# A change to a kernel

A Trainium2 kernel in raw Bass. Each change is traced through the code before it is run; then its result is given, and at the end why.

## The inputs

From the reference program:

~~~python
D_MODEL = 2048
BATCH = 1
SEQ = 256
DEPTH = 1
D_CONV = 512
N_CONV_GROUPS = 4
D_ATT = 1024
N_HEADS = 8
HEAD_DIM = 128
D_CFM = 512
N_CFM_GROUPS = 4
D_MIX = D_CONV + D_ATT + D_CFM
D_IN = 3 * D_CONV + 3 * D_ATT + 2 * D_CFM
SHORT_CONV_W = 3
CFM_CONV_W = 31
MOBA_BLOCK = 256
MOBA_TOPK = 3
Q_CHUNK = 64
N_GROUPS = 4
EXPERTS_PER_GROUP = 8
N_EXPERTS = N_GROUPS * EXPERTS_PER_GROUP
TOPK_IN_GROUP = 2
D_EXPERT = 512
ROW_BLOCK = 128
EPS = 1e-6
NEG = -1e30
kernel_name = 'hymba_parallel_conv_moba_conformer_hmoe'
_drawn_inputs = setup_inputs
def setup_inputs(seed: int = 0) -> dict:
    key = jax.random.key(seed)
    ks = jax.random.split(key, 20)
    L, D = DEPTH, D_MODEL
    def nrm(k, shape, scale):
        return jax.random.normal(k, shape, jnp.float32) * scale
    return {
        'x': nrm(ks[0], (BATCH, SEQ, D), 1.0),
        'norm1_g': 1.0 + nrm(ks[1], (L, D), 0.01),
        'w_in': nrm(ks[2], (L, D, D_IN), D ** -0.5),
        'conv_a_w': nrm(ks[3], (L, SHORT_CONV_W, D_CONV), SHORT_CONV_W ** -0.5),
        'conv_c_w': nrm(ks[4], (L, CFM_CONV_W, D_CFM), CFM_CONV_W ** -0.5),
        'conv_c_b': nrm(ks[5], (L, D_CFM), 0.01),
        'ln_c_g': 1.0 + nrm(ks[6], (L, D_CFM), 0.01),
        'ln_c_b': nrm(ks[7], (L, D_CFM), 0.01),
        'w_out': nrm(ks[8], (L, D_MIX, D), D_MIX ** -0.5),
        'norm2_g': 1.0 + nrm(ks[9], (L, D), 0.01),
        'router_g_w': nrm(ks[10], (L, D, N_GROUPS), D ** -0.5),
        'router_g_b': nrm(ks[11], (L, N_GROUPS), 0.01),
        'router_e_w': nrm(ks[12], (L, D, N_EXPERTS), D ** -0.5),
        'router_e_b': nrm(ks[13], (L, N_EXPERTS), 0.01),
        'w_gate': nrm(ks[14], (L, N_EXPERTS, D, D_EXPERT), D ** -0.5),
        'w_up': nrm(ks[15], (L, N_EXPERTS, D, D_EXPERT), D ** -0.5),
        'w_down': nrm(ks[16], (L, N_EXPERTS, D_EXPERT, D), D_EXPERT ** -0.5),
        'final_g': 1.0 + nrm(ks[17], (D,), 0.01),
    }
def setup_inputs(seed=0):
    import zlib
    import numpy as np
    out = dict(_drawn_inputs(seed))
    spreads = {}
    factors = {'norm1_g': 2.909,
     'conv_c_b': 3.441,
     'ln_c_g': 14.004,
     'ln_c_b': 49.054,
     'norm2_g': 3.218,
     'router_g_b': 8.883,
     'router_e_b': 19.693,
     'final_g': 180.779}
    for name, (base, spread) in spreads.items():
        noise = np.random.default_rng([zlib.crc32(name.encode()), seed]).standard_normal(out[name].shape)
        drawn = base * np.exp(spread * noise) if base else spread * noise
        out[name] = __import__('jax').numpy.asarray(drawn.astype(out[name].dtype))
    for name, factor in factors.items():
        out[name] = (out[name] * factor).astype(out[name].dtype)
    return out
~~~

## The kernel

This version passes the check below. Parts that the changes do not touch are left out, as marked.

~~~python
from contextlib import ExitStack
import concourse.bass as bass
from concourse import mybir
ALU = mybir.AluOpType
ACT = mybir.ActivationFunctionType
AX = mybir.AxisListType
F32 = mybir.dt.float32
F32R = mybir.dt.float32r
BF16 = mybir.dt.bfloat16
I32 = mybir.dt.int32
U32 = mybir.dt.uint32
P = 128
S = 256
T = S // P
D = 2048
C = D // P
NB = 512
# ... lines 18 to 24 left out
W_ROWS = 64
OVER = SLOTS // W_ROWS - 1
HD = D // 2
EPS = 1e-6
STAGES = 4
CM = C // STAGES
PARTS = 3
CW = C * NB // STAGES
# ... lines 33 to 40 left out
BLOCKS = D // NB
PIECES = 6
RING = 9
EARLY = 7
FIRST_LOADS = EARLY + 1
# ... lines 46 to 51 left out
PIECE = C * NB // 2
PART = PIECE // 2
# ... lines 54 to 63 left out
R_LG, R_LB = R_CB + 1, R_CB + 2
N_PAR = R_LB + 1
def hybrid_moe_program(nc, a, out):
    with ExitStack() as ctx:
        def sb(name, shape, dt=F32):
            return ctx.enter_context(nc.sbuf_tensor(name, shape, dt))
        def sem(name):
            return ctx.enter_context(nc.semaphore(name))
        x_tok = sb("x_tok", [P, T, D])
        with ExitStack() as early:
            bias_d = early.enter_context(nc.sbuf_tensor("bias_d", [P, 3 * P], F32))
            rstdT = early.enter_context(nc.sbuf_tensor("rstdT", [P, S], F32))
            parT = early.enter_context(nc.sbuf_tensor("parT", [P, J, N_PAR], F32))
# ... lines 77 to 84 left out
        with ExitStack() as early:
            h_both = early.enter_context(nc.sbuf_tensor("h_both", [P, C * 2 * S], F32R))
            stage = [early.enter_context(nc.sbuf_tensor(f"stage{m}", [P, CW], F32)) for m in range(STAGES)]
            w_hi = [early.enter_context(nc.sbuf_tensor(f"w_hi{i}", [P, CW], F32R)) for i in range(PARTS)]
            w_lo = [early.enter_context(nc.sbuf_tensor(f"w_lo{i}", [P, CW], F32R)) for i in range(PARTS)]
# ... lines 90 to 102 left out
        def u3(at, a_, b_, pat="p (a b) -> p a b"):
            return zone_u[:, at:at + a_ * b_].rearrange(pat, a=a_)
        hT_hi, hT_lo = (h_both[:, :].rearrange("p (c z s) -> p z c s", c=C, z=2)[:, z] for z in range(2))
        h_tok = u3(0, T, D)
        h_tok_c = zone_u[:, 0:T * D].rearrange("p (t k c) -> p t c k", t=T, c=C)
        x_tok_c = x_tok[:, :, :].rearrange("p t (k c) -> p t c k", c=C)
        x_split = x_parts[:, :].rearrange("p (q z t c k) -> p z t q c k", q=QUARTERS, z=2, t=T, c=CM)
        par = zone_u[0:N_PAR, T * D:T * D + NB]
        rg = zone_u[:, T * D + NB:T * D + NB + C * GROUPS]
        re = zone_u[:, T * D + 2 * NB:T * D + 2 * NB + C * E]
# ... lines 113 to 128 left out
        y_rows = sb("y_rows", [P, HD])
        ident = sb("ident", [P, P])
        warm = sb("warm", [1, 1])
        ones = sb("ones", [P, P])
        before = sb("before", [P, P])
        g1 = sb("g1", [P, C])
# ... lines 135 to 144 left out
        sq_parts = sb("sq_parts", [P, T, BLOCKS])
# ... lines 146 to 155 left out
        sq_final = sb("sq_final", [P, T, D // NB])
# ... lines 157 to 168 left out
        final_w = ring[FINAL_SLOT][:, 0:D]
        sorted_rows = sb("sorted_rows", [P, (C + 1) * SLOTS])
        x_sorted = sorted_rows[:, 0:C * SLOTS].rearrange("p (c n) -> p c n", c=C)
        x_sorted_pad = sorted_rows[:, C * SLOTS:C * SLOTS + P]
        lent_piece = sorted_rows[:, PIECE:2 * PIECE]
        yT_hi, yT_lo = (z[:, :].rearrange("p (c s) -> p c s", c=C) for z in (y_hi, y_lo))
        def x_of(z, t, c):
            return x_split[:, z, t, c // CM, c % CM, :]
        def x_block(z, t, b):
            return x_split[:, z, t, :, :, b * NB // C:(b + 1) * NB // C]
        def x_rows(t, b):
            return x_tok[:, t, b * NB:(b + 1) * NB].rearrange("p (k q c) -> p q c k", q=QUARTERS, c=CM)
        bank = [ctx.enter_context(nc.psum_tensor(f"bank{i}", [P, NB], F32)) for i in range(8)]
        x_loaded = [[sem(f"x_loaded{t}_{h}") for h in range(2)] for t in range(T)]
        w_early = sem("w_early")
# ... lines 184 to 189 stand in the diff
        router_loaded = sem("router_loaded")
        w_loaded = [sem(f"w_loaded{m}") for m in range(STAGES)]
        hi_made = sem("hi_made")
        lo_made = sem("lo_made")
        used = sem("used")
        consts = sem("consts")
        pads = sem("pads")
# ... lines 197 to 218 left out
        sum_sq = sem("sum_sq")
        sq_made = sem("sq_made")
        warm_set = sem("warm_set")
        mean_sq = sem("mean_sq")
        root = sem("root")
        h_ready = sem("h_ready")
        turned = sem("turned")
        short_tap = sem("short_tap")
        turned_dve = sem("turned_dve")
        turned_act = sem("turned_act")
# ... lines 229 to 291 left out
        SS, MS, RT_, RSTD = col(0, 2), col(2, 2), col(4, 2), col(6, 2)
        NMAX, ESUM, ERCP, MAX = (small[:, 8 * i:8 * i + 8] for i in range(1, 5))
# ... lines 294 to 308 left out
        def expert_pieces(e):
            gate, up, down = (a[n][0][bass.ds(e, 1)].rearrange("e (p x) n -> p (e x n)", p=P)
                              for n in ("w_gate", "w_up", "w_down"))
            half = [slice(h * PIECE, (h + 1) * PIECE) for h in range(2)]
            return [w[:, at] for at in half for w in (gate, up)] + [down[:, at] for at in half]
        HALF = (slice(0, PART), slice(PART, PIECE))
        def piece_at(e, k):
# ... lines 316 to 319 left out
            turn, at = divmod(n - FIRST_LOADS, RING)
# ... lines 321 to 324 left out
        def load(sp, b, chunks, first=0):
            for m, src in list(enumerate(chunks))[first:]:
                if not (isinstance(b, int) and b == 0):
                    sp.wait_ge(lo_made, chunk(4 * b + (m - 4)))
# ... lines 329 to 331 left out
                sp.dma_start(dst, src).then_inc(w_loaded[m], 16)
        def split_hi(act, b, br, m):
            act.wait_ge(w_loaded[m], b * 16 + 16)
            if not (isinstance(b, int) and 4 * b + m < PARTS):
                act.wait_ge(used, chunk(4 * b + (m - PARTS)))
            nc.scalar.activation(w_hi[(br + m) % PARTS][:, :], stage[m][:, :], ACT.Copy).then_inc(hi_made, 1)
        def split_lo(dve, b, br, m):
            i = (br + m) % PARTS
            dve.wait_ge(hi_made, chunk(4 * b + m))
            nc.vector.tensor_tensor(w_lo[i][:, :], stage[m][:, :], w_hi[i][:, :].bitcast(F32),
                                    ALU.subtract).then_inc(lo_made, 1)
# ... lines 343 to 351 left out
        def _(sp):
            for t in range(T):
                for h in range(2):
                    at = slice(h * HD, (h + 1) * HD)
                    sp.dma_start(x_tok[:, t, at], a["x"][0, t * P:(t + 1) * P, at]).then_inc(x_loaded[t][h], 16)
            sp.dma_start(g1[:, :], a["norm1_g"][0].rearrange("(p c) -> p c", c=C)).then_inc(g1_loaded, 16)
            chunks = columns(w_in, FIRST_BLOCKS[0])
            for c in range(0, CM, 2):
                sp.dma_start(stage[0][:, c * NB:(c + 2) * NB].rearrange("p (c n) -> p c n", c=2),
                             chunks[0][:, c:c + 2, :]).then_inc(w_loaded[0] if c else w_early, 16)
# ... lines 362 to 390 left out
            sp.wait_ge(lo_made, chunk(LAST_OUT + 1))
            load_piece(slot_of(0, up_last), first[up_last])
            sp.wait_ge(lo_made, chunk(LAST_OUT + 3))
# ... lines 394 to 416 left out
            for h in range(2):
                sp.wait_ge(sorted_done, CM * (h + 1))
# ... lines 419 to 422 left out
            for h in range(2):
                sp.wait_ge(sorted_done, CM * (h + 3))
# ... lines 425 to 472 left out
            sp.dma_start(final_w, a["final_g"].rearrange("(o d) -> o d", o=1).broadcast_to([P, D])).then_inc(fg_loaded, 16)
# ... lines 474 to 481 left out
            for i, (t, at) in enumerate(FINAL_PARTS):
                sp.wait_ge(fin_ready, i + 1)
                sp.dma_start(out[t * P:(t + 1) * P, at], x_tok[:, t, at]).then_inc(stored, 16)
            sp.wait_ge(stored, 16 * len(FINAL_PARTS))
        @block.gpsimd
        def _(pool):
            step = [0]
            def link(ins):
                step[0] += 1
                ins.then_inc(pool_step, 1)
                pool.wait_ge(pool_step, step[0])
            pool.memset(warm[:, :], 1.0).then_inc(warm_set, 1)
            pool.memset(ones[:, :], 1.0).then_inc(consts, 1)
            link(pool.memset(ident[:, :], 0.0))
            pool.affine_select(out=ident[:, :], in_=ident[:, :], compare_op=ALU.not_equal, fill=1.0,
# ... lines 497 to 499 left out
            link(pool.iota(bias_d[:, P:3 * P], pattern=[[1, 2 * P]], base=-P, channel_multiplier=-1,
# ... lines 501 to 505 left out
            link(pool.memset(before[:, :], 1.0))
# ... lines 507 to 510 left out
            link(pool.tensor_copy(before_b[:, :], before[:, :]))
            pool.tensor_tensor(from_b[:, :], ones_b[:, :], before_b[:, :], ALU.subtract).then_inc(consts, 1)
            pool.iota(ramp[:, :], pattern=[[-1, E]], base=E, channel_multiplier=0,
                      allow_small_or_imprecise_dtypes=True).then_inc(consts, 1)
            pool.iota(iota_win[:, :], pattern=[[0, 2], [1, W_ROWS]], base=0, channel_multiplier=0,
                      allow_small_or_imprecise_dtypes=True)
            pool.iota(grp_of[:, :], pattern=[[1, GROUPS], [0, PER_GROUP]], base=0, channel_multiplier=0,
                      allow_small_or_imprecise_dtypes=True).then_inc(consts, 1)
# ... lines 519 to 524 stand in the diff
            pool.tensor_tensor(rw[:, :, 0:GROUPS], rg.rearrange("p (c g) -> p c g", c=C),
                               scale.broadcast_to([P, C, GROUPS]), ALU.mult).then_inc(rw_ready, 1)
            pool.tensor_tensor(rw[:, :, GW:], re.rearrange("p (c g) -> p c g", c=C),
                               scale.broadcast_to([P, C, E]), ALU.mult).then_inc(rw_ready, 1)
            pool.wait_ge(rw_ready, RW_STEPS)
            pool.wait_ge(turned, C // 2)
            pool.wait_ge(par_turned, 1)
# ... lines 532 to 534 left out
        def _(act):
            step = [0]
            def link(ins):
                step[0] += 1
                ins.then_inc(act_step, 1)
                act.wait_ge(act_step, step[0])
            act.wait_ge(warm_set, 1)
            nc.scalar.activation(warm[:, :], warm[:, :], ACT.Sqrt).then_inc(warm_set, 1)
# ... lines 543 to 549 stand in the diff
                act.wait_ge(mean_sq, t + 1)
                nc.scalar.activation(RT_[:, t:t + 1], MS[:, t:t + 1], ACT.Sqrt).then_inc(root, 1)
            def first_chunk_hi(c):
                at = slice(c * NB, (c + 1) * NB)
                nc.scalar.activation(w_hi[0][:, at], stage[0][:, at], ACT.Copy).then_inc(first_hi, 1)
            def turned_hi(ks):
                for k in ks:
                    act.wait_ge(turned, k + 1)
                    for i in range(2):
                        nc.scalar.activation(hT_hi[:, 2 * k + i, :], bank[4 + k % 4][:, i * S:(i + 1) * S], ACT.Copy,
# ... lines 560 to 576 stand in the diff
            def split_block(b, br, between):
                split_hi(act, b, br, 0)
                split_hi(act, b, br, 1)
                between()
                split_hi(act, b, br, 2)
                split_hi(act, b, br, 3)
            def nothing():
                pass
            def a_out():
                act.wait_ge(pads, 2)
                act.wait_ge(used, chunk(3))
                for j in range(J):
                    nc.scalar.activation(hcT[:, j, TAPS_C - 1:HCW], bank[j][:, S:], ACT.Copy).then_inc(proj_act, 1)
            def gate_out():
                act.wait_ge(used, chunk(7))
                for j in range(J):
                    nc.scalar.activation(tmpT[:, j, :], bank[4 + j][:, S:], ACT.Copy).then_inc(proj_act, 1)
# ... lines 594 to 596 left out
            def cg_out():
                act.wait_ge(used, chunk(11))
                for j in range(J):
                    nc.scalar.activation(zT[:, j, TAPS_A - 1:ZC], bank[j][:, S:], ACT.Copy).then_inc(proj_act, 1)
            def xv_out():
                act.wait_ge(used, chunk(15))
                for j in range(J):
                    nc.scalar.activation(xvT[:, j, :], bank[4 + j][:, S:], ACT.Copy).then_inc(proj_act, 1)
            for b, out_of_former in enumerate((a_out, gate_out, cg_out, xv_out), 1):
                split_block(b, b % 3, out_of_former)
            for m in range(PARTS):
                split_hi(act, N_FIRST, N_FIRST % 3, m)
            act.wait_ge(used, chunk(19))
            for j in range(J):
                nc.scalar.activation(bgT[:, j, :], bank[j][:, S:], ACT.Copy).then_inc(proj_act, 1)
            for j in range(J):
                act.wait_ge(y_f32, j + 1)
                nc.scalar.activation(yT_hi[:, j, :], tmpT[:, j, :], ACT.Copy).then_inc(y_hi_made, 1)
            for f in range(N_HALVES):
                b0, g = f * 3 + N_FIRST, f * HALF_HEADS
                kb, vb, nb = (N_FIRST + 1) % 3, (N_FIRST + 2) % 3, N_FIRST % 3
                split_hi(act, b0, nb, 3)
                split_hi(act, b0 + 1, kb, 0)
                split_hi(act, b0 + 1, kb, 1)
                act.wait_ge(used, chunk(4 * b0 + 3))
                for j in range(J):
                    nc.scalar.activation(qT[:, j, :], bank[4 + j][:, S:], ACT.Copy, scale=float(P) ** -0.5).then_inc(proj_act, 1)
                split_hi(act, b0 + 1, kb, 2)
                split_hi(act, b0 + 1, kb, 3)
                split_hi(act, b0 + 2, vb, 0)
                split_hi(act, b0 + 2, vb, 1)
                act.wait_ge(used, chunk(4 * b0 + 7))
                for j in range(J):
                    nc.scalar.activation(kT[:, j, :], bank[j][:, S:], ACT.Copy).then_inc(proj_act, 1)
                split_hi(act, b0 + 2, vb, 2)
# ... lines 632 to 635 left out
                split_hi(act, b0 + 2, vb, 3)
                for h in range(HALF_HEADS):
                    act.wait_ge(neg_max, g + (h + 1))
                    for lo, hi, i in ((0, P, 2 * h), (P, 3 * P, 2 * h + 1)):
                        nc.scalar.activation(logits[:, h, lo:hi], logits[:, h, lo:hi], ACT.Exp, bias=NMAX[:, i:i + 1],
                                             accum_out=ESUM[:, i:i + 1]).then_inc(exps, 1)
                split_hi(act, b0 + 3, nb, 0)
# ... lines 643 to 645 left out
                split_hi(act, b0 + 3, nb, 1)
                act.wait_ge(used, chunk(4 * b0 + 11))
                for t in range(T):
                    nc.scalar.activation(v_tok[:, t, :], bank[4 + t][:, :], ACT.Copy).then_inc(proj_act, 1)
                for h in range(HALF_HEADS):
                    act.wait_ge(probs_turned, g + (h + 1))
                    nc.scalar.activation(logits[:, h, :], bank[TURN_BANK[h]][:, 0:SOFT], ACT.Copy).then_inc(probsT_ready, 1)
                for h in range(HALF_HEADS):
                    act.wait_ge(att_out, g + (h + 1))
                    nc.scalar.activation(yT_hi[:, bass.ds(g + (J + h), 1), :].rearrange("p a s -> p (a s)"),
                                         bank[OUT_BANK[h]][:, 0:S], ACT.Copy).then_inc(y_hi_made, 1)
                split_hi(act, b0 + 3, nb, 2)
            for j in range(J):
                act.wait_ge(ln_scaled, j + 1)
                nc.scalar.activation(cvT[:, j, :], cvT[:, j, :], ACT.Silu, bias=parT[:, j, R_LB:R_LB + 1],
                                     scale=parT[:, j, R_LG:R_LG + 1]).then_inc(ln_out, 1)
            for j in range(J):
                act.wait_ge(ln_out, j + 1)
                nc.scalar.activation(yT_hi[:, 3 * J + j, :], cvT[:, j, :], ACT.Copy).then_inc(y_hi_made, 1)
            split_hi(act, OUT_BLOCK0, OUT_BLOCK0 % 3, 3)
            nc.scalar.activation(warm[:, :], warm[:, :], ACT.Sqrt)
            def squares(b, t):
# ... lines 668 to 670 left out
                nc.scalar.activation(sq_out[t], x_tok[:, t, b * NB:(b + 1) * NB],
                                     ACT.Square, accum_out=sq_parts[:, t, b:b + 1]).then_inc(sq_made, 1)
            def rows_hi(b, t):
                act.wait_ge(mixed_added, T * b + t + 1)
                nc.scalar.activation(x_block(0, t, b), x_rows(t, b), ACT.Copy).then_inc(x_hi_made, 1)
            def turned_out(b):
                act.wait_ge(x_turned, T * b + 1)
                nc.scalar.activation(xT[:, 0, :], bank[4][:, :], ACT.Copy).then_inc(xT_act, 1)
# ... lines 679 to 685 left out
            def root_of_tile(t):
                act.wait_ge(mean_sq, T + t + 1)
                nc.scalar.activation(RT_[:, t:t + 1], MS[:, t:t + 1], ACT.Sqrt).then_inc(root, 1)
# ... lines 689 to 693 left out
            nc.scalar.activation(xT[:, 1, 0:NB // 2], bank[5][:, 0:NB // 2], ACT.Copy).then_inc(xT_half, 1)
# ... lines 695 to 697 left out
            for t in range(T):
                nc.scalar.activation(gexp[:, t, :], lg[:, t, 0:GW], ACT.Exp, bias=NEG_GM[:, t:t + 1],
                                     accum_out=GSUM[:, t:t + 1]).then_inc(gates_exp, 1)
# ... lines 701 to 703 left out
            def window(t):
                first = act.value_load(start_i[0:1, bass.ds(t, 1)], min_val=0, max_val=SLOTS)
                nc.scalar.activation(win, x_sorted_from(first), ACT.Copy).then_inc(win_ready, 1)
            def silu_rows(t, at=IN_BANK):
                act.wait_ge(root_made, t + 1)
                act.wait_ge(in_used, QUARTERS * t + QUARTERS)
                nc.scalar.activation(silu_g[:, :], bank[at][0:W_ROWS, :], ACT.Silu,
                                     scale=root_row[0:W_ROWS, :]).then_inc(silu_done, 1)
            def turned_rows(t):
# ... lines 713 to 715 left out
                nc.scalar.activation(gatesT[:, :], bank[4][:, 0:T * P], ACT.Copy).then_inc(gatesT_ready, 1)
                act.wait_ge(down_used, J * t + J)
                nc.scalar.activation(y_rows[:, 0:NB], bank[4][:, :], ACT.Copy).then_inc(y_act, 1)
# ... lines 719 to 722 left out
            def sort_out(c):
                act.wait_ge(sorted_done, c + 1)
                nc.scalar.activation(x_sorted[:, c, :], bank[SORT_BANK[c % len(SORT_BANK)]][:, :], ACT.Copy,
                                     scale=g2[:, c:c + 1]).then_inc(sorted_act, 1)
# ... lines 727 to 746 left out
            def final_squares(t, i):
                n = BACK_ORDER[i]
                act.wait_ge(returned, RETURNS * (E - 1) + RETURNS // 2 + t * (D // NB) + i + 1)
                nc.scalar.activation(zone_u[:, (4 * t + n) * NB:(4 * t + n + 1) * NB], x_tok[:, t, n * NB:(n + 1) * NB],
                                     ACT.Square, accum_out=sq_final[:, t, n:n + 1]).then_inc(fin_squared, 1)
            def final_root(t):
                act.wait_ge(fin_ms, t + 1)
                nc.scalar.activation(RT_[:, t:t + 1], MS[:, t:t + 1], ACT.Sqrt).then_inc(fin_root, 1)
            for n in range(D // NB):
                final_squares(0, n)
            for n in range(D // NB):
# ... lines 758 to 761 left out
        @block.vector
        def _(dve):
            step = [0]
            def link(ins):
                step[0] += 1
                ins.then_inc(dve_step, 1)
# ... lines 768 to 796 stand in the diff
            first_chunk_lo(1)
            dve.wait_ge(hi_made, 1)
# ... lines 799 to 807 stand in the diff
            dve.wait_ge(par_turned, 1)
            V.tensor_copy(parT[:, :, :], bank[7][:, 0:J * N_PAR].rearrange("p (j n) -> p j n", j=J)).then_inc(par_ready, 1)
            def split_block(b, br, between=None):
                for m in range(STAGES):
                    split_lo(dve, b, br, m)
                    if between is not None:
                        between(m)
            def summed(n, j, at, former, scale=1.0):
                dve.wait_ge(proj_act, former + j + 1)
                V.scalar_tensor_tensor(at, bank[4 * (n % 2) + j][:, 0:S], scale, at, ALU.mult, ALU.add).then_inc(proj_sum, 1)
# ... lines 818 to 821 left out
            def gated(m):
# ... lines 823 to 833 left out
                for j in range(J):
                    V.tensor_scalar(cvT[:, j, :], hcT[:, j, 0:S], parT[:, j, R_WC:R_WC + 1],
                                    parT[:, j, R_CB:R_CB + 1], ALU.mult, ALU.add).then_inc(conv_tap, 1)
            def taps(first, last):
                with dve.Fori(first, last) as i:
                    for j in range(J):
                        dve.wait_ge(conv_tap, i * J + (j + 1 - J))
                        V.scalar_tensor_tensor(cvT[:, j, :], hcT[:, j, bass.ds(i, S)], parT[:, j, bass.ds(i + R_WC, 1)],
                                               cvT[:, j, :], ALU.mult, ALU.add).then_inc(conv_tap, 1)
# ... lines 843 to 851 left out
            def xv_out(m):
                if m == 1:
# ... lines 854 to 860 left out
                    for i in range(TAPS_A):
                        for j in range(J):
# ... lines 863 to 865 left out
                            else:
                                dve.wait_ge(short_tap, (i - 1) * J + j + 1)
                                ins = V.scalar_tensor_tensor(tmpT[:, j, :], zT[:, j, i:i + S], w, tmpT[:, j, :],
                                                             ALU.mult, ALU.add)
                            ins.then_inc(short_tap, 1)
            split_block(4, 1, xv_out)
            for m in range(PARTS):
                split_lo(dve, N_FIRST, N_FIRST % 3, m)
# ... lines 874 to 879 left out
            for j in range(J):
                dve.wait_ge(y_hi_made, j + 1)
                V.tensor_tensor(yT_lo[:, j, :], tmpT[:, j, :], yT_hi[:, j, :].bitcast(F32), ALU.subtract).then_inc(ya_ready, 1)
# ... lines 883 to 886 left out
            for f in range(N_HALVES):
# ... lines 888 to 892 left out
                for i, n in enumerate(BETWEEN):
                    if i >= 1:
                        split_lo(dve, b0 + (0 if i == 1 else 1), nb if i == 1 else kb, 3 if i == 1 else i - 2)
# ... lines 896 to 903 left out
                def biased(h):
                    dve.wait_ge(scores, g + (h + 1))
                    att(V.scalar_tensor_tensor(logits[:, h, :], bias_d[:, :], 0.5 ** (h + 1),
                                               bank[SCORE_BANK[h]][:, 0:SOFT], ALU.mult, ALU.add), 2 * h + 1)
                    V.tensor_reduce(MAX[:, 2 * h:2 * h + 1], logits[:, h, 0:P], AX.X, ALU.max)
                    att(V.tensor_reduce(MAX[:, 2 * h + 1:2 * h + 2], logits[:, h, P:SOFT], AX.X, ALU.max), 2 * h + 2)
                    V.tensor_scalar(NMAX[:, 2 * h:2 * h + 2], MAX[:, 2 * h:2 * h + 2], -1.0, None, ALU.mult).then_inc(neg_max, 1)
                def normalised(h):
                    dve.wait_ge(exps, f * (2 * HALF_HEADS) + (2 * h + 2))
                    att(V.reciprocal(ERCP[:, 2 * h:2 * h + 2], ESUM[:, 2 * h:2 * h + 2]), 2 * HALF_HEADS + h + 1)
# ... lines 914 to 916 left out
                split_lo(dve, b0 + 2, vb, 0)
                split_lo(dve, b0 + 2, vb, 1)
                for j in range(J):
                    summed(0, j, kT[:, j, :], pa + J)
                if f == N_HALVES - 1:
                    dve.wait_ge(ln_mean, 1)
                    for j in range(J):
                        V.scalar_tensor_tensor(cvT[:, j, :], bank[MEAN_BANK][:, 0:S], -1.0 / NB, cvT[:, j, :], ALU.mult,
                                               ALU.add).then_inc(ln_centred, 1)
                biased(0)
                biased(1)
                split_lo(dve, b0 + 2, vb, 2)
                if f == N_HALVES - 1:
                    dve.wait_ge(ln_var, 1)
                    V.tensor_scalar(rstdT[:, :], bank[VAR_BANK][:, 0:S], 1.0 / NB, EPS, ALU.mult, ALU.add).then_inc(ln_eps, 1)
                biased(2)
                biased(3)
                split_lo(dve, b0 + 2, vb, 3)
# ... lines 935 to 937 left out
                split_lo(dve, b0 + 3, nb, 0)
                split_lo(dve, b0 + 3, nb, 1)
                if f == N_HALVES - 1:
                    dve.wait_ge(ln_root, 1)
                    link(V.reciprocal(rstdT[:, :], rstdT[:, :]))
                    for j in range(J):
                        V.tensor_tensor(cvT[:, j, :], cvT[:, j, :], rstdT[:, :], ALU.mult).then_inc(ln_scaled, 1)
                for h in range(HALF_HEADS):
                    dve.wait_ge(y_hi_made, g + (J + h + 1))
                    at = bass.ds(g + (J + h), 1)
                    V.tensor_tensor(yT_lo[:, at, :].rearrange("p a s -> p (a s)"), bank[OUT_BANK[h]][:, 0:S],
                                    yT_hi[:, at, :].bitcast(F32).rearrange("p a s -> p (a s)"),
                                    ALU.subtract).then_inc(att_copied, 1)
                split_lo(dve, b0 + 3, nb, 2)
            for j in range(J):
                dve.wait_ge(y_hi_made, J + N_HEADS + j + 1)
                V.tensor_tensor(yT_lo[:, 3 * J + j, :], cvT[:, j, :], yT_hi[:, 3 * J + j, :].bitcast(F32),
                                ALU.subtract).then_inc(yc_ready, 1)
            split_lo(dve, OUT_BLOCK0, OUT_BLOCK0 % 3, 3)
            def add_tile(b, t):
                at = x_tok[:, t, b * NB:(b + 1) * NB]
                V.tensor_tensor(at, at, bank[MIXED_BANK[b % 2] + t][:, :], ALU.add).then_inc(mixed_added, 1)
# ... lines 960 to 966 left out
            def rows_lo(b, t):
                dve.wait_ge(x_hi_made, T * b + t + 1)
                V.tensor_tensor(x_block(1, t, b), x_rows(t, b), x_block(0, t, b).bitcast(F32),
                                ALU.subtract).then_inc(x_lo_made, 1)
# ... lines 971 to 986 left out
            def after(n):
                dve.wait_ge(route_step, n)
            LAST = BLOCKS - 1
            def mean_of_tile(t):
                after(did(V.tensor_reduce(SS[:, t:t + 1], sq_parts[:, t, :], AX.X, ALU.add)))
                V.tensor_scalar(MS[:, t:t + 1], SS[:, t:t + 1], 1.0 / D, EPS, ALU.mult, ALU.add).then_inc(mean_sq, 1)
            def root_of_tile(t):
# ... lines 994 to 1000 stand in the diff
            def group_max(t):
                return did(V.max(gmax[:, t, :], lg[:, t, 0:GW]))
            def group_index(t):
                return did(V.max_index(gidx[:, t, :], gmax[:, t, :], lg[:, t, 0:GW]))
            def other_group(t):
                return did(V.tensor_tensor(masked[:, t, :], grp_of[:, :], gidx[:, t, 0:1].broadcast_to([P, E]), ALU.not_equal))
            def mask_others(t):
                return did(V.scalar_tensor_tensor(masked[:, t, :], masked[:, t, :], MASKED, lg[:, t, GW:], ALU.mult, ALU.add))
# ... lines 1009 to 1020 left out
            last = x_tok[:, 0, LAST * NB:]
            after(did(V.scalar_tensor_tensor(sq_out[0], last, 1.0, last, ALU.mult, ALU.mult, accum_out=sq_parts[:, 0, LAST:])))
# ... lines 1023 to 1068 left out
            V.tensor_tensor(DIFF, emax[:, :, 1], emax[:, :, 0], ALU.subtract).then_inc(gates_in, 1)
            after(chosen)
            for t in range(T):
                dve.wait_ge(places_done, t + 1)
                for k in range(2):
                    n[t] = did(V.scalar_tensor_tensor(mine[:, k, t, :], iota_row[:, 0:E], choice(t, k), bank[4 + t][:, 0:E],
                                                      ALU.is_equal, ALU.mult, accum_out=SLOT[:, k * T + t:k * T + t + 1]))
# ... lines 1076 to 1078 left out
                V.scalar_tensor_tensor(pick[:, t, :], iota_row[:, :], SLOT[:, T + t:T + t + 1],
                                       pick[:, t, :].bitcast(F32), ALU.is_equal, ALU.add).then_inc(pick_ready, 1)
# ... lines 1081 to 1093 left out
            V.tensor_tensor(counts[:, 0:E], s33[:, 1:E + 1], s33[:, 0:E], ALU.subtract)
# ... lines 1095 to 1135 left out
            def made_roots(t):
                dve.wait_ge(gates_turned, t + 1)
                V.tensor_reduce(root_row[:, :], bank[4][:, 0:T * P], AX.X, ALU.add).then_inc(root_made, 1)
            def return_rows(t, h, banks):
                for i, n in enumerate(BACK_ORDER):
                    dve.wait_ge(scattered, RETURNS * t + (4 * h + i + 1))
                    at = x_tok[:, h, n * NB:(n + 1) * NB]
                    V.scalar_tensor_tensor(at, bank[banks[n]][:, :], gate_of[:, h, bass.ds(t, 1)], at, ALU.mult,
                                           ALU.add).then_inc(returned, 1)
# ... lines 1145 to 1155 left out
            def upper_rows(t):
# ... lines 1157 to 1159 left out
                V.tensor_copy(y_rows[:, NB:HD], bank[5][:, :]).then_inc(y_dve, 1)
# ... lines 1161 to 1165 left out
            a1 = did(V.tensor_scalar(SHARE2, Q2, 1.0, None, ALU.add))
# ... lines 1167 to 1169 left out
            a1 = did(V.reciprocal(SHARE1, SHARE2))
            after(a1)
            a1 = did(V.tensor_tensor(SHARE1, SHARE1, RT_, ALU.mult))
# ... lines 1173 to 1177 left out
            link(V.tensor_copy(start, starts[:, 0:E]))
# ... lines 1179 to 1214 left out
            with dve.If(flag > 0):
                mask, now, kept = crowd_mask[:, :], crowd_now[:, :, :], crowd_kept[:, :]
                for i in range(OVER):
# ... lines 1218 to 1220 left out
                    crowd_link(V.tensor_reduce(kept, now, AX.X, ALU.add))
                    V.tensor_scalar(rank[:, :, E + i], kept, starts[:, E + i:E + i + 1], None, ALU.subtract)
                    crowd_link(V.tensor_tensor(now, gate_of[:, :, 0:E], every, ALU.mult))
                    crowd_link(V.tensor_reduce(gate_of[:, :, E + i], now, AX.X, ALU.add))
                    crowd_link(V.tensor_tensor(now, root_of[:, :, 0:E], every, ALU.mult))
                    crowd_link(V.tensor_reduce(root_of[:, :, E + i], now, AX.X, ALU.add))
# ... lines 1227 to 1234 left out
            def final_mean(t):
                dve.wait_ge(fin_squared, (D // NB) * (t + 1))
                link(V.tensor_reduce(SS[:, t:t + 1], sq_final[:, t, :], AX.X, ALU.add))
                V.tensor_scalar(MS[:, t:t + 1], SS[:, t:t + 1], 1.0 / D, EPS, ALU.mult, ALU.add).then_inc(fin_ms, 1)
            final_mean(0)
            for i, (t, at) in enumerate(FINAL_PARTS):
                if i == 1:
                    final_mean(1)
                if at.start == 0:
                    dve.wait_ge(fin_root, t + 1)
                    link(V.reciprocal(RSTD[:, t:t + 1], RT_[:, t:t + 1]))
                V.scalar_tensor_tensor(x_tok[:, t, at], x_tok[:, t, at], RSTD[:, t:t + 1], final_w[:, at],
                                       ALU.mult, ALU.mult).then_inc(fin_ready, 1)
        @block.tensor
        def _(pe):
            M = nc.tensor
            def keep(n):
                for i in range(n):
                    M.matmul(bank[0][:, 0:P], ones_b[:, :], before_b[:, :], start=True, stop=True)
            def turn(ks, t):
                for k in ks:
                    if k >= 4:
                        pe.wait_ge(turned_dve, 2 * (k - 3))
                    for i in range(2):
                        ins = M.transpose(bank[4 + k % 4][:, i * S + t * P:i * S + (t + 1) * P],
                                          h_tok_c[:, t, 2 * k + i, :], ident[:, :])
                    if t == T - 1:
                        ins.then_inc(turned, 1)
            pe.wait_ge(consts, START_CONSTS)
            keep(KEEP_START)
            pe.wait_ge(h_ready, 1)
            turn(range(4), 0)
# ... lines 1267 to 1274 stand in the diff
                pe.wait_ge(turned_dve, C)
                for j in range(J):
                    ins = M.transpose(bank[7][:, j * N_PAR:(j + 1) * N_PAR], par[:, j * P:(j + 1) * P], ident[0:N_PAR, 0:N_PAR])
                ins.then_inc(par_turned, 1)
            def parts(b, br, m):
                pe.wait_ge(lo_made, chunk(4 * b + m))
                i = (br + m) % PARTS
                return w_hi[i][:, :], w_lo[i][:, :]
            def products(dst, pairs, start, stop):
                for i, (stationary, moving) in enumerate(pairs):
                    ins = M.matmul(dst, stationary, moving, start=start and i == 0, stop=stop and i == 2)
                return ins
            def channel_pair(dst, hi, lo, c, i, j):
                at = slice(i * NB + j * P, i * NB + (j + 1) * P)
                both = h_both[:, c * 2 * S:(c + 1) * 2 * S]
                if c < C - 1:
                    M.matmul(dst[:, :], hi[:, at], both, start=(c == 0), stop=False)
                    return M.matmul(dst[:, 0:S], lo[:, at], hT_hi[:, c, :], start=False, stop=False)
                M.matmul(dst[:, 0:S], lo[:, at], hT_hi[:, c, :], start=False, stop=False)
                return M.matmul(dst[:, :], hi[:, at], both, start=False, stop=True)
            def channels(b, br, banks, before_chunk=None):
                for m in range(STAGES):
# ... lines 1297 to 1299 left out
                    for j in range(J):
                        for i in range(CM):
                            ins = channel_pair(banks[j], hi, lo, m * CM + i, i, j)
                    ins.then_inc(used, 1)
            def rows(b, br, banks, left_hi, left_lo, before_chunk=None, by_tile=None):
                for m in range(STAGES):
# ... lines 1306 to 1308 left out
                    if by_tile is None or m < STAGES - 1:
                        order = [(i, t) for i in range(CM) for t in range(T)]
                    else:
                        order = [(i, t) for t in range(T) for i in range(CM)]
                    for i, t in order:
                        c, at, tt = m * CM + i, slice(i * NB, (i + 1) * NB), slice(t * P, (t + 1) * P)
                        ins = products(banks[t][:, :], ((left_hi[:, c, tt], hi[:, at]), (left_hi[:, c, tt], lo[:, at]),
                                                        (left_lo[:, c, tt], hi[:, at])), c == 0, c == C - 1)
                        if by_tile is not None and m == STAGES - 1:
                            by_tile(i, t, ins)
# ... lines 1319 to 1325 stand in the diff
                if m == STAGES - 1:
                    turn_params()
                for i in range(CM):
# ... lines 1329 to 1339 stand in the diff
                    pe.wait_ge(par_ready, 1)
                if b in (2, 3, 4):
                    pe.wait_ge(proj_sum, J * (b - 1))
                channels(b, b % 3, bank[4 * (b % 2):4 * (b % 2) + 4])
            pe.wait_ge(proj_sum, 4 * J)
            for f in range(N_HALVES):
                b0, g, pa = f * 3 + N_FIRST, f * HALF_HEADS, f * (2 * J + T) + N_FIRST * J
# ... lines 1347 to 1351 left out
                def convolved_mean(m):
# ... lines 1353 to 1355 left out
                    for j in range(J):
                        pe.wait_ge(conv_tap, (TAPS_C - 1) * J + j + 1)
                        ins = M.matmul(bank[MEAN_BANK][:, 0:S], ones[:, :], cvT[:, j, :], start=(j == 0), stop=(j == J - 1))
                    ins.then_inc(ln_mean, 1)
                channels(b0 + 1, (N_FIRST + 1) % 3, bank[0:4], convolved_mean)
                def all_scores(m):
# ... lines 1362 to 1368 left out
                    for h in range(HALF_HEADS):
                        dst = bank[SCORE_BANK[h]]
                        M.matmul(dst[:, 0:P], qT[:, h, 0:P], kT[:, h, 0:P], start=True, stop=True)
                        M.matmul(dst[:, P:SOFT], qT[:, h, P:S], kT[:, h, :], start=True, stop=True).then_inc(scores, 1)
                    if f == N_HALVES - 1:
                        for j in range(J):
                            pe.wait_ge(ln_square, j + 1)
                            ins = M.matmul(bank[VAR_BANK][:, 0:S], ones[:, :], sqT[:, j, :], start=(j == 0), stop=(j == J - 1))
                        ins.then_inc(ln_var, 1)
                rows(b0 + 2, (N_FIRST + 2) % 3, bank[4:6], hT_hi, hT_lo, all_scores)
                if f == N_HALVES - 1:
                    pe.wait_ge(ln_eps, 1)
                for h in range(HALF_HEADS):
                    pe.wait_ge(probs_ready, g + (h + 1))
                    for i in range(3):
                        ins = M.transpose(bank[TURN_BANK[h]][:, i * P:(i + 1) * P], logits[:, h, i * P:(i + 1) * P], ident[:, :])
                    ins.then_inc(probs_turned, 1)
                pe.wait_ge(proj_act, pa + (2 * J + T))
                for h in range(HALF_HEADS):
                    pe.wait_ge(probsT_ready, g + (h + 1))
                    dst, hd = bank[OUT_BANK[h]], slice(h * P, (h + 1) * P)
                    M.matmul(dst[:, 0:P], v_tok[:, 0, hd], logits[:, h, 0:P], start=True, stop=True)
                    M.matmul(dst[:, P:S], v_tok[:, 0, hd], logits[:, h, P:2 * P], start=True, stop=False)
                    M.matmul(dst[:, P:S], v_tok[:, 1, hd], logits[:, h, 2 * P:SOFT], start=False, stop=True).then_inc(att_out, 1)
# ... lines 1393 to 1401 left out
            def turn_tile(b, t):
                x_j = x_tok[:, t, b * NB:(b + 1) * NB].rearrange("p (k j) -> p j k", j=J)
                pe.wait_ge(mixed_added, T * b + t + 1)
                for j in range(J):
                    other = b == BLOCKS - 1 and t == T - 1 and j >= 2
                    ins = M.transpose(bank[4 if other else 4 + t][:, j * P:(j + 1) * P], x_j[:, j, :], ident[:, :])
# ... lines 1408 to 1410 left out
            def score_tile(b, t):
# ... lines 1412 to 1416 left out
                for j in range(J):
                    if b == BLOCKS - 1 and t == T - 1 and j == 2:
                        pe.wait_ge(xT_dve, b + 1)
                    ins = M.matmul(bank[6 + t][:, 0:RW], xT[:, t, j * P:(j + 1) * P], rw[:, b * J + j, :],
                                   start=(b == 0 and j == 0), stop=(b == BLOCKS - 1 and j == J - 1))
                ins.then_inc(scored, 1)
            def first_tile_out(i, t, ins):
                if t == 0 and i == CM - 1:
# ... lines 1425 to 1485 left out
            def gate_up(t, q, gate, up, rows_of, into=IN_BANK, part=range(C // QUARTERS)):
                half, dst = (q % 2) * PART, bank[into]
# ... lines 1488 to 1550 left out
            def first_expert(q):
                pe.wait_ge(sorted_dve, CM // 2 * (q + 1))
                pe.wait_ge(sorted_act, CM // 2 * (q + 1))
# ... lines 1554 to 1674 left out
~~~

## The check

Each version is built for the chip and then run in the instruction-level simulator with its race detector on. The run must end, and the outputs must be finite and agree with the reference within bounds. A version can fail by a data race, a semaphore race, a deadlock, NaN or inf, wrong values, a read of memory that it has not written, or a refusal by the build. The simulator fills memory that was never written with NaN and refuses most reads of bytes that still belong to an earlier tile.

## Change 1, to the kernel above

~~~diff
--- before.py
+++ after.py
@@ -184,6 +184,9 @@
         first_hi = sem("first_hi")
         first_lo = sem("first_lo")
         rstd_made = sem("rstd_made")
+        second_hi = sem("second_hi")
+        second_lo = sem("second_lo")
+        h_rest = sem("h_rest")
         h_quarter = [sem(f"h_quarter{q}") for q in range(2)]
         par_loaded = sem("par_loaded")
         g1_loaded = sem("g1_loaded")
@@ -519,6 +522,13 @@
             pool.iota(iota_row[:, :], pattern=[[1, SLOTS]], base=0, channel_multiplier=0,
                       allow_small_or_imprecise_dtypes=True).then_inc(consts, 1)
             link(pool.memset(rw[:, :, GROUPS:GW], 0.0))
+            def scaled_rest(t, cs):
+                return pool.tensor_scalar(h_tok_c[:, t, cs, :], x_tok_c[:, t, cs, :], RSTD[:, t:t + 1], None, ALU.mult)
+            pool.wait_ge(rstd_made, 1)
+            scaled_rest(0, slice(2 * CM, C)).then_inc(h_rest, 1)
+            pool.wait_ge(rstd_made, 2)
+            scaled_rest(1, slice(CM, 2 * CM)).then_inc(h_quarter[1], 1)
+            scaled_rest(1, slice(2 * CM, C)).then_inc(h_rest, 1)
             pool.wait_ge(router_loaded, ROUTER_LOADS)
             pool.memset(rbias[:, GROUPS:GW], MASKED)
             scale = g2r[:, :, :].rearrange("p b j -> p (b j)").unsqueeze(2)
@@ -543,7 +553,7 @@
             act.wait_ge(warm_set, 2)
             for t in range(T):
                 for h in range(2):
-                    at = slice(h * HD, (h + 1) * HD)
+                    at = slice(h * HD, D - NB if t and h else (h + 1) * HD)
                     act.wait_ge(x_loaded[t][h], 16)
                     nc.scalar.activation(h_tok[:, t, at], x_tok[:, t, at], ACT.Square,
                                          accum_out=sq_parts[:, t, h:h + 1]).then_inc(sum_sq, 1)
@@ -560,17 +570,17 @@
                                              scale=g1[:, 2 * k + i:2 * k + i + 1]).then_inc(turned_act, 1)
             act.wait_ge(w_early, 16)
             first_chunk_hi(0)
-            act.wait_ge(rstd_made, 1)
-            nc.scalar.activation(h_tok_c[:, T - 1, CM:2 * CM, :], x_tok_c[:, T - 1, CM:2 * CM, :], ACT.Copy,
-                                 scale=RSTD[:, T - 1:T]).then_inc(h_quarter[1], 1)
             act.wait_ge(g1_loaded, 16)
             turned_hi(range(1))
             first_chunk_hi(1)
             act.wait_ge(w_loaded[0], 16)
             nc.scalar.activation(w_hi[0][:, 2 * NB:], stage[0][:, 2 * NB:], ACT.Copy).then_inc(hi_made, 1)
             turned_hi(range(1, 2))
-            split_hi(act, 0, 0, 1)
-            turned_hi(range(2, 4))
+            act.wait_ge(w_loaded[1], 16)
+            for h in range(2):
+                at = slice(h * 2 * NB, (h + 1) * 2 * NB)
+                nc.scalar.activation(w_hi[1][:, at], stage[1][:, at], ACT.Copy).then_inc(hi_made if h else second_hi, 1)
+                turned_hi(range(2 + h, 3 + h))
             split_hi(act, 0, 0, 2)
             turned_hi(range(4, C // 2))
             split_hi(act, 0, 0, 3)
@@ -768,29 +778,35 @@
                 dve.wait_ge(dve_step, step[0])
             V = nc.vector
             dve.sem_inc(att_copied, HALF_HEADS)
-            for t in range(T):
-                dve.wait_ge(sum_sq, 2 * t + 2)
-                link(V.tensor_tensor(SS[:, t:t + 1], sq_parts[:, t, 0:1], sq_parts[:, t, 1:2], ALU.add))
-                V.tensor_scalar(MS[:, t:t + 1], SS[:, t:t + 1], 1.0 / D, EPS, ALU.mult, ALU.add).then_inc(mean_sq, 1)
-                dve.wait_ge(root, t + 1)
-                if t == 0:
-                    link(V.reciprocal(RSTD[:, t:t + 1], RT_[:, t:t + 1]))
-                    V.tensor_scalar(h_tok[:, t, :], x_tok[:, t, :], RSTD[:, t:t + 1], None, ALU.mult).then_inc(h_ready, 1)
-            def scaled(cs):
-                return V.tensor_scalar(h_tok_c[:, T - 1, cs, :], x_tok_c[:, T - 1, cs, :], RSTD[:, T - 1:T], None, ALU.mult)
+            dve.wait_ge(sum_sq, 2)
+            link(V.tensor_tensor(SS[:, 0:1], sq_parts[:, 0, 0:1], sq_parts[:, 0, 1:2], ALU.add))
+            V.tensor_scalar(MS[:, 0:1], SS[:, 0:1], 1.0 / D, EPS, ALU.mult, ALU.add).then_inc(mean_sq, 1)
+            dve.wait_ge(root, 1)
+            V.reciprocal(RSTD[:, 0:1], RT_[:, 0:1]).then_inc(rstd_made, 1)
+            dve.wait_ge(rstd_made, 1)
+            def scaled(t, cs):
+                return V.tensor_scalar(h_tok_c[:, t, cs, :], x_tok_c[:, t, cs, :], RSTD[:, t:t + 1], None, ALU.mult)
             def first_chunk_lo(c):
                 at = slice(c * NB, (c + 1) * NB)
                 dve.wait_ge(first_hi, c + 1)
                 V.tensor_tensor(w_lo[0][:, at], stage[0][:, at], w_hi[0][:, at].bitcast(F32), ALU.subtract).then_inc(first_lo, 1)
             def turned_lo(cs):
                 for c in cs:
-                    dve.wait_ge(turned_act, 2 * (c // 2) + 2)
+                    dve.wait_ge(turned_act, c + 1)
                     at = (c % 2) * S
                     V.scalar_tensor_tensor(hT_lo[:, c, :], bank[4 + c // 2 % 4][:, at:at + S], g1[:, c:c + 1],
                                            hT_hi[:, c, :].bitcast(F32), ALU.mult, ALU.subtract).then_inc(turned_dve, 1)
-            V.reciprocal(RSTD[:, T - 1:T], RT_[:, T - 1:T]).then_inc(rstd_made, 1)
-            dve.wait_ge(rstd_made, 1)
-            scaled(slice(0, CM)).then_inc(h_quarter[0], 1)
+            scaled(0, slice(0, 2 * CM)).then_inc(h_ready, 1)
+            dve.wait_ge(x_loaded[1][1], 16)
+            V.scalar_tensor_tensor(h_tok[:, 1, D - NB:], x_tok[:, 1, D - NB:], 1.0, x_tok[:, 1, D - NB:], ALU.mult, ALU.mult,
+                                   accum_out=sq_parts[:, 1, 2:3]).then_inc(sum_sq, 1)
+            dve.wait_ge(sum_sq, 5)
+            link(V.tensor_reduce(SS[:, 1:2], sq_parts[:, 1, 0:3], AX.X, ALU.add))
+            V.tensor_scalar(MS[:, 1:2], SS[:, 1:2], 1.0 / D, EPS, ALU.mult, ALU.add).then_inc(mean_sq, 1)
+            dve.wait_ge(root, 2)
+            V.reciprocal(RSTD[:, 1:2], RT_[:, 1:2]).then_inc(rstd_made, 1)
+            dve.wait_ge(rstd_made, 2)
+            scaled(1, slice(0, CM)).then_inc(h_quarter[0], 1)
             first_chunk_lo(0)
             dve.wait_ge(g1_loaded, 16)
             turned_lo(range(2))
@@ -799,9 +815,15 @@
             V.tensor_tensor(w_lo[0][:, 2 * NB:], stage[0][:, 2 * NB:], w_hi[0][:, 2 * NB:].bitcast(F32),
                             ALU.subtract).then_inc(lo_made, 1)
             turned_lo(range(2, CM))
-            scaled(slice(2 * CM, C)).then_inc(h_ready, 1)
-            split_lo(dve, 0, 0, 1)
-            turned_lo(range(CM, 2 * CM))
+            for h in range(2):
+                at = slice(h * 2 * NB, (h + 1) * 2 * NB)
+                if h:
+                    dve.wait_ge(hi_made, 2)
+                else:
+                    dve.wait_ge(second_hi, 1)
+                V.tensor_tensor(w_lo[1][:, at], stage[1][:, at], w_hi[1][:, at].bitcast(F32),
+                                ALU.subtract).then_inc(lo_made if h else second_lo, 1)
+                turned_lo(range(CM + 2 * h, CM + 2 * h + 2))
             split_lo(dve, 0, 0, 2)
             turned_lo(range(2 * CM, C))
             split_lo(dve, 0, 0, 3)
@@ -994,7 +1016,7 @@
                 dve.wait_ge(root, T + t + 1)
                 V.reciprocal(RSTD[:, t:t + 1], RT_[:, t:t + 1]).then_inc(h_ready, 1)
             def logits_of(t):
-                dve.wait_ge(h_ready, T + t + 1)
+                dve.wait_ge(h_ready, t + 2)
                 dve.wait_ge(scored, T * LAST + t + 1)
                 return did(V.scalar_tensor_tensor(lg[:, t, :], bank[6 + t][:, 0:RW], RSTD[:, t:t + 1], rbias[:, :],
                                                   ALU.mult, ALU.add))
@@ -1267,8 +1289,6 @@
             keep(KEEP_ROOT)
             pe.wait_ge(h_quarter[0], 1)
             turn(range(2), T - 1)
-            pe.wait_ge(h_quarter[1], 1)
-            turn(range(2, 4), T - 1)
             keep(KEEP_SPLIT)
             def turn_params():
                 pe.wait_ge(par_loaded, 16 * 5)
@@ -1319,7 +1339,7 @@
                     ins.then_inc(used, 1)
             for m in range(STAGES):
                 if m == 1:
-                    pe.wait_ge(h_ready, T)
+                    pe.wait_ge(h_rest, 2)
                     for k in range(4, C // 2):
                         for t in range(T):
                             turn((k,), t)
@@ -1329,11 +1349,16 @@
                     c = m * CM + i
                     if c < 2:
                         pe.wait_ge(first_lo, c + 1)
+                    elif m == 1 and i < 2:
+                        pe.wait_ge(second_lo, 1)
                     else:
                         pe.wait_ge(lo_made, chunk(m))
                     pe.wait_ge(turned_dve, c + 1)
                     for j in range(J):
                         ins = channel_pair(bank[j], w_hi[m % PARTS], w_lo[m % PARTS], c, i, j)
+                    if c == 1:
+                        pe.wait_ge(h_quarter[1], 1)
+                        turn(range(2, 4), T - 1)
                 ins.then_inc(used, 1)
             for b in range(1, N_FIRST):
                 if b == 1:
~~~

### Trace

1. Hunks in order.
- Adds semaphores `second_hi`, `second_lo` and `h_rest`.
- Pool: three `tensor_scalar` ops write `h_tok_c` (tile 0 chunks 8-15; tile 1 chunks 4-7 and 8-15), waiting on `rstd_made` and incrementing `h_rest` and `h_quarter[1]`.
- ACT: the square of tile 1, half 1 shrinks to columns 1024-1535.
- ACT: the quarter copy and its `rstd_made` wait go. `stage[1]` is split in two halves with `turned_hi(2)` and `turned_hi(3)` between.
- DVE: the tile loop is unrolled, with a third square part for columns 1536-2047. `rstd_made` counts to 2. `turned_lo` waits for `turned_act` at c + 1 instead of 2*(c//2)+2.
- DVE: `w_lo[1]` is made in two halves, and the rest scaling is removed.
- DVE: the `h_ready` wait becomes t + 2.
- PE: `turn(range(2, 4), T - 1)` moves after c == 1. `h_rest` replaces `h_ready`, T. `second_lo` is waited at m = 1, i < 2.

2. Coverage of `h_tok`. C = 16 and CM = 4. Tile 0: DVE writes chunks 0-7 and increments `h_ready`; Pool writes 8-15. Tile 1: DVE writes 0-3, Pool writes 4-7 then 8-15. PE `turn(range(4), 0)` reads 2k+i = 0-7 behind `h_ready` 1. Tile 1 k = 0, 1 reads 0-3 behind `h_quarter[0]`; k = 2, 3 reads 4-7 behind `h_quarter[1]`; k = 4-7 reads 8-15 of both tiles behind `h_rest` 2. Every read has its writer.

3. Do the squares still write scratch under a new value? ACT writes its squares into `h_tok`. `rstd_made` 1 follows `sum_sq` 2, so tile 0 scratch is finished before DVE or Pool rewrites it. `rstd_made` 2 follows `sum_sq` 5, which needs ACT's four increments and DVE's one. Tile 1 is covered, and the x loads that Pool reads are ordered by the same chain.

4. Can other increments meet `sum_sq` 2? DVE's own increment is issued after that wait, so only ACT's first two can meet it. The five at the second wait are all the printed increments. The `sq_parts[:, 1, 0:3]` slots are written: 0 and 1 by ACT, 2 by DVE; the tensor has BLOCKS = 4 of them. Columns 0-1023, 1024-1535 and 1536-2047 sum the full row. DVE's part waits for `x_loaded[1][1]`.

5. The removed ACT wait on `rstd_made` belonged to the removed quarter copy. The remaining ACT instructions there do not read RSTD. Pool reads `RSTD[:, t:t + 1]` after 1 and 2 respectively; `RT_` is read by DVE after `root` 1 and 2. Pool's operands are all SBUF and fp32, so its lack of PSUM access does not matter.

6. `h_ready` totals: one from the first scaling, then one per `root_of_tile`. `logits_of(0)` needs 2 and `logits_of(1)` needs 3. The count closes.

7. Deadlock through the moved turn? PE c = 0 needs `first_lo` 1 and `turned_dve` 1; c = 1 needs 2 and 2. DVE reaches those from `turned_act` 1, 2 and `first_hi` 1, 2. ACT supplies them with `turned` 1 only, which PE's k = 0 gave before the loop. After c = 1, PE turns k = 2, 3, giving `turned` 3 and 4. ACT then makes `second_hi`, k = 2, `hi_made` 2, k = 3. DVE follows with chunks 4-7, `turned_dve` 8. PE's k = 7 waits for `turned_dve` 8, which needs nothing from m = 1. No cycle appears.

8. PSUM under PE: k = 2, 3 goes to banks 6 and 7, while open groups are in banks 0-3. Turn k = 4 overwrites bank 4 after `turned_dve` 2, when ACT and DVE have finished both halves. No open accumulation is cleared by these transposes.

9. Halves of `w_hi[1]` and `w_lo[1]`: columns 0-1023 and 1024-2047. PE c = 4, 5 uses i = 0, 1, columns 0-1023, behind `second_lo`. c = 6, 7 waits `lo_made`, chunk(1), the second chunk's count. `hi_made` and `lo_made` each still gain one for m = 1. The definition of `chunk` is left out; its use for c = 6, 7 is unchanged.

10. Now `turned_lo`'s relaxed wait. ACT runs, for each i, `nc.scalar.activation(hT_hi[:, 2 * k + i, :], bank[4 + k % 4][:, i * S:(i + 1) * S], ACT.Copy, ...)` with one increment each and nothing between i = 0 and i = 1. First trip k = 0: ACT reads bank 4 columns 0-255, `turned_act` = 1, then at once bank 4 columns 256-511. DVE, c = 0, waits `turned_act` 1 and reads bank 4 columns 0-255. Is that DVE read ordered against ACT's second read? The old wait was 2, after both ACT reads. The new wait is 1, and ACT waits for nothing from DVE before i = 1. The `hT_hi` data dependency is satisfied, but the two bank accesses are unordered.

11. Do disjoint columns save it? The Trainium skill's PSUM page states that two different engines in the same bank and quadrant at once raise a collision, ScalarE read with VectorE read included, whether they touch the same bytes or disjoint columns. Both cover all 128 partitions, so all four quadrants coincide.

12. Middle and last trips. k = 3: c = 6 waits `turned_act` 7, while ACT's i = 1 on bank 7 produces 8. k = 7: c = 14 waits 15, while ACT reads bank 7's upper half for 16. DVE may arrive late on some pairs (it may be busy with a split), but for each even c no line forces it to. For c = 0 DVE reaches its wait after `first_chunk_lo(0)` and `g1_loaded`, near ACT's own start of `turned_hi(range(1))`, so overlap is plausible.

13. Other shared-bank accesses keep the two readers apart: `summed` waits `proj_act` for the ACT read of the same bank. `y_rows` uses bank 4 for ACT and bank 5 for DVE. The relaxed wait is the exception.

14. Weighing: coverage, counts, scratch order and progress close. The remaining fault is the unordered ACT and DVE reads of one bank for each even c, starting at bank 4. If the detector treats only writes as conflicting, the version would pass, since values are right. With bank conflicts counted, the forecast is a PSUM conflict reported as a race.

Verdict before the run: it fails with a data race (chance of passing: 40 in 100).

### Result

The version failed with a data race.

~~~text
PsumBankConflict: PSUM bank conflict (core 0): DVE READ(bank4) and the earlier Activation READ(bank4) both use PSUM bank 4, partitions 0-31, and nothing orders them: the earlier instruction is Activation instruction #10 and engine DVE is only synchronized with Activation instructions through #9.
Prior Instruction I-561 : ACT Activation out=[dt.float32r@h_both_set+512:[[8192, 128], [1, 256]]] in=[dt.float32@bank4_set+256:[[512, 128], [1, 256]], 0, dt.float32@g1_set+1:[[16, 128], [1, 1]], 0] func=ActivationFunctionType.Copy  update:S[turned_act]++1
Current Instruction I-1196 : DVE TensorScalarPtr wait:S[turned_act]>=1 out=[dt.float32r@h_both_set+256:[[8192, 128], [1, 256]]] in=[dt.float32@bank4_set:[[512, 128], [1, 256]], dt.float32@g1_set:[[16, 128], [1, 1]], dt.float32@h_both_set:[[8192, 128], [1, 256]]] op0=AluOpType.mult reverse0=False op1=AluOpType.subtract reverse1=False apply_transpose=False is_tensor_scalar_addr=False is_scalar_tensor_tensor=True is_tensor_tensor_scan=False negate_second_output=False  update:S[turned_dve]++1
~~~

## Trying a fix

Steps 10 to 12 found this fault: the message's DVE instruction I-1196 is `turned_lo` for c = 0, waiting `turned_act` 1, and Activation #10, I-561, is `turned_hi`'s read at i = 1 of bank 4 from column 256. Restoring 2 * (c // 2) + 2 covers every even c.

~~~diff
--- before.py
+++ after.py
@@ -793,5 +793,5 @@
             def turned_lo(cs):
                 for c in cs:
-                    dve.wait_ge(turned_act, c + 1)
+                    dve.wait_ge(turned_act, 2 * (c // 2) + 2)
                     at = (c % 2) * S
                     V.scalar_tensor_tensor(hT_lo[:, c, :], bank[4 + c // 2 % 4][:, at:at + S], g1[:, c:c + 1],
~~~

The restored count puts both Activation reads of a bank before the first DVE read of it, for all eight pairs. ACT issues both reads of a pair without waiting on DVE, so no cycle arises, and c = 14 asks for 16, which is the total. The halves of chunk 1 and the Pool scaling stay. The risk left is a second fault hidden behind the first, in the new Pool writes or in left-out lines. Chance of passing: 85 in 100.

The patched version passed the check.

The run confirms that the restored wait removes the reported conflict and that the new Pool and split counts close; the patched version was not run on a chip. The patch cures the fault, since both ACT reads of a bank again precede DVE's first. It gives up the overlap of DVE's even chunk with ACT's odd one, the change's `c + 1` count. The later even chunks were not tested alone.

## Why change 1 failed

The deciding rule is in the Trainium skill's PSUM page: reads by two engines in one bank and quadrant at the same time collide and mostly return wrong data, at disjoint columns too. Before the change, the wait of `2 * (c // 2) + 2` stood after both ACT reads of the bank. A chip run could be harmed whenever the two reads overlap (not run).

The trace in hindsight. The forecast was right. Step 10 decided it with the exact pair, and step 11 supplied the rule for reads in disjoint columns. Step 1's "between" is loose, since `turned_hi` for k = 3 follows the second half, as step 7 has it. The message settles step 14's doubt about a detector that counts only writes: two reads are reported. It also shows that the "plausible" overlap of step 12 is not needed, since missing order is enough. Step 12's later even chunks have the same missing order in the code, but the message names only c = 0. Step 9 rests on `chunk`, whose definition is left out. Step 13's claim that the relaxed wait is "the exception" sampled a few accesses, with many bank readers in left-out lines. The patched version passed, so no second fault was hidden behind this one in the check.

To carry over. When a wait between two engines reading PSUM is loosened from a pair to a single item, check which bank the producer engine touches next: accesses by two engines to one bank and quadrant that nothing orders can collide, at disjoint columns too and even when both are reads.
